# Modulated trunk layer with top-64 prompt attention, paged samples and gated branches

A Trainium2 kernel in Tile, and a series of changes to it. Each change is traced through the code, then its result is given.

The kernel carries 256 prompt tokens and 8 samples through one layer, streaming modulation items ("m") and weight items ("w") in the order of `STREAM`. SP loads each item into a raw buffer, a weight item is split into high and low F32R halves, and PE runs three matmuls for each k into a PSUM accumulator. The modulation items give `mA`, `mB` and `mG`, and `mod_piece` makes the normalized activations `hh` and `hl` piece by piece. Every `product` ends with one `tasks.run()`, which advances the `POST` generators by one tick, so the tick counts fix the order in which attention and branch work is written into the code. Tile derives the waits from tile accesses and lends out the slots of each tag: 6 for `big`, 12 for `w`, and 3, 3 and 2 for the PSUM tags.

## The inputs

The reference program's inputs, by name, type and shape:

~~~text
x_prompt: float32 [1, 256, 2048]
x_sample: float32 [8, 1, 2048]
c_prompt: float32 [1, 2048]
c_sample: float32 [8, 2048]
cache_k: float32 [1, 20, 128, 4, 128]
cache_v: float32 [1, 20, 128, 4, 128]
cache_kidx: float32 [1, 20, 128, 64]
state_conv: float32 [1, 8, 3, 2048]
state_h: float32 [1, 8, 2048]
page_table: int32 [8, 2]
w_mod: float32 [1, 2048, 6144]
b_mod: float32 [1, 6144]
g_pre: float32 [1, 2048]
w_in: float32 [1, 2048, 22608]
g_v: float32 [1, 2048]
w_s: float32 [1, 8, 128, 128]
b_s: float32 [1, 8, 128]
w_conv: float32 [1, 4, 2048]
b_conv: float32 [1, 2048]
w_rg_a: float32 [1, 16, 128, 128]
b_rg_a: float32 [1, 2048]
w_rg_x: float32 [1, 16, 128, 128]
b_rg_x: float32 [1, 2048]
lam: float32 [1, 2048]
w_pa: float32 [1, 2048, 2048]
w_pb: float32 [1, 2048, 2048]
w_pc: float32 [1, 2048, 2048]
w_out: float32 [1, 2048, 2048]
g_post: float32 [1, 2048]
~~~

## The kernel

This version passes the check below. Parts that the changes do not touch are left out, as marked.

~~~python
from collections import defaultdict
from contextlib import ExitStack
import concourse.bass as bass
import concourse.tile as tile
from concourse import mybir
from concourse._compat import with_exitstack
F32 = mybir.dt.float32
F32R = mybir.dt.float32r
I32 = mybir.dt.int32
AF = mybir.ActivationFunctionType
OP = mybir.AluOpType
PSUM = bass.MemoryType.PSUM
P = 128
D = 2048
KB = D // P
NP = 256
NS = 8
T = NP + NS
PAGES = 2
N_PHYS = 20
KEYS = 257
EPS = 1e-6
FILL = -3.0e38
TAKEN = -3.4e38
MASKED = -1.0e30
TOPK = 64
SCALE = 128.0 ** -0.5
U, VA, ZA, XB, ZB, Q, K, V, QI, KI, WI, ZC, GM = (
    0, 2048, 4096, 6144, 8192, 10240, 12288, 12800, 13312, 14336, 14400, 14416, 16464)
ORDER = [("ki", 0)]
ORDER += [("k", j) for j in range(4)] + [("v", j) for j in range(4)] + [("qi", j) for j in range(8)]
ORDER += [("va", j) for j in range(KB)] + [("q", j) for j in range(KB)] + [("zc", j) for j in range(KB)]
ORDER += [x for j in range(KB) for x in (("g2", j), ("pc", j))]
ORDER += [x for j in range(KB) for x in (("u", j), ("za", j))]
ORDER += [x for j in range(KB) for x in (("g0", j), ("pa", j))]
ORDER += [x for j in range(KB) for x in (("xb", j), ("zb", j), ("g1", j - 1)) if x[1] >= 0]
ORDER += [("g1", KB - 1)] + [("pb", j) for j in range(KB)] + [("out", j) for j in range(KB)]
EARLY = 32
PIECES = [(0, 1), (1, 1), (2, 2), (4, 4), (8, 4), (12, 4)]
FOLLOW = [[(0, 0, 1), (8, 0, 1), (16, 0, 1)],
          [(0, 1, 1), (24, 0, 2), (8, 1, 1), (28, 0, 2), (16, 1, 1)]]
FOLLOW += [[(j, k0, nk) for j in range(0, EARLY, 8 // nk)] for k0, nk in PIECES[2:]]
GATES = [(0, 8), (8, 8)]
NRAW = 6
AHEAD = 2
NEAR = 60
CUT = 2
MOD_BY = 22
BATCH = [1, 2, 2, 4, 4, 4, 4, 4]
def _mods():
    out, off = [], 0
    for width in [256 * nk for _, nk in PIECES] + [128 * nk for _, nk in GATES]:
        per = max(1, 1024 // width)
        out.append([])
        for k in range(0, KB, per):
            out[-1].append((width, list(range(k, k + per)), off))
            off += width * per * P
    return out
MODS = _mods()
def _stream():
    items, n = [("m", 0, i) for i in range(len(MODS[0]))], 0
    for q, units in enumerate(FOLLOW):
        ms = [("m", q + 1, i) for i in range(len(MODS[q + 1]))] if q + 1 < len(PIECES) else []
        done = 0
        for x, (j, k0, nk) in enumerate(units):
            while done < len(ms) and (x == 2 if q == 0 else done * MOD_BY * len(units) <= x * EARLY * len(ms)):
                items.append(ms[done])
                done += 1
            items.append(("w", n, [(t, k0, nk) for t in range(j, j + 8 // nk)]))
            n += 1
        assert done == len(ms)
    gate = [("m", q, i) for q in range(len(PIECES), len(MODS)) for i in range(len(MODS[q]))]
    units = 0
    for j in range(EARLY, len(ORDER)):
        for k0 in (0, 8):
            items.append(("w", n, [(j, k0, 8)]))
            n += 1
            if gate and ORDER[j][0] in ("u", "za", "g0", "pa"):
                if units % 16 in (2, 4, 6, 8):
                    items.append(gate.pop(0))
                units += 1
    assert not gate
    return items
STREAM = _stream()
C_GPRE, C_GV, C_GPOST, C_BMOD, C_BCONV, C_WCONV, C_BA, C_BX, C_LAM, C_SH, C_SC, C_END = (
    0, 16, 32, 48, 96, 112, 176, 192, 208, 224, 352, 736)
class Tasks:
    def __init__(self):
        self.at = defaultdict(list)
        self.now = 0
    def spawn(self, gen, delay=1):
        self.at[self.now + delay].append(gen)
    def run(self):
        for gen in self.at.pop(self.now, []):
            d = next(gen, None)
            if d is not None:
                self.at[self.now + d].append(gen)
        self.now += 1
    def drain(self):
        while self.at:
            self.run()
@with_exitstack
def trunk_kernel(ctx: ExitStack, tc: tile.TileContext, a: dict, o: dict):
    nc = tc.nc
    act, dve, pool, pe, sp = nc.scalar, nc.vector, nc.gpsimd, nc.tensor, nc.sync
    const = ctx.enter_context(tc.tile_pool(name="const", bufs=1))
    big = ctx.enter_context(tc.tile_pool(name="big", bufs=6))
    wpool = ctx.enter_context(tc.tile_pool(name="wpool", bufs=1))
    work = ctx.enter_context(tc.tile_pool(name="work", bufs=1))
    ps = ctx.enter_context(tc.tile_pool(name="ps", bufs=1, space=PSUM))
    phase = ExitStack()
    ctx.enter_context(tc.manual_schedule())
    def slot(name, dt=F32, shape=(P, KB, T)):
        return big.tile(list(shape), dt, name=name, tag="big")
    def w(name, n=T, dt=F32):
        return work.tile([P, n], dt, name=name, tag="w", bufs=12)
    def acc(name):
        return ps.tile([P, 512], F32, name=name, tag="acc", bufs=3)
    def pss(name):
        return ps.tile([P, 512], F32, name=name, tag="s", bufs=3)
    def pst(name):
        return ps.tile([P, 512], F32, name=name, tag="t", bufs=2)
# ... lines 123 to 128 left out
    ct = const.tile([P, KB, 9], F32, name="ct")
    sp.dma_start(ct.rearrange("p k r -> p (k r)"), a["cT"])
    par = const.tile([P, C_END], F32, name="par")
    cpad = const.tile([P, KB, 32], F32, name="cpad")
    pool.memset(cpad, 0.0)
    ones = const.tile([P, P], F32, name="ones")
# ... lines 135 to 140 left out
    ident = const.tile([P, P], F32, name="ident")
    dve.tensor_scalar(ident, jp, 0.0, None, op0=OP.is_equal)
    def prm(c, k, n=1):
        return par[:, c + k:c + k + n]
    mA = const.tile([P, KB, 9], F32, name="mA")
    mB = const.tile([P, KB, 9], F32, name="mB")
    mG = const.tile([P, KB, 9], F32, name="mG")
    bsc1 = const.tile([P, KB], F32, name="bsc1")
    hb = const.tile([P, 2 * KB], F32, name="hb")
    sqacc = const.tile([P, T], F32, name="sqacc")
    vsr = const.tile([P, KB, NS], F32, name="vsr")
    rowc = const.tile([P, 16], F32, name="rowc")
    xs = const.tile([P, KB, NS], F32, name="xs")
# ... lines 154 to 160 left out
    cp = phase.enter_context(tc.tile_pool(name="attn", bufs=1))
    def ctile(name, shape, dt=F32, bufs=1):
        return cp.tile(list(shape), dt, name=name, tag=name, bufs=bufs)
# ... lines 164 to 184 left out
    RAW = {}
    S = {}
    rawx = slot("rawx", shape=(P, 4, 8 * P))
    free = {"w": [wpool.tile([P, 8 * P], F32, name=f"raw{n}") for n in range(NRAW)],
            "m": [wpool.tile([P, 8 * P], F32, name=f"rawm{n}") for n in range(4)]}
# ... lines 190 to 194 left out
    def next_load(now):
        while resting and resting[0][0] < now:
            r = resting.pop(0)[1]
            if ahead["m"] and (ahead["m"][0] <= lent or not any(r is x for x in extra)):
                free["m"].append(r)
        if ahead["m"] and ahead["m"][0] > lent:
            free["m"] = [x for x in free["m"] if not any(x is y for y in extra)]
        return min((ahead[x][0] for x in "wm" if ahead[x] and free[x]), default=None)
    def load(i):
        it = items[i]
        ahead[it[0]].pop(0)
        r = RAW[i] = free[it[0]].pop(0)
        if it[0] == "m":
            width, ks, off = MODS[it[1]][it[2]]
            n = width * len(ks)
            sp.dma_start(r[:, :n], bass.AP(tensor=a["wmod"].tensor, offset=off, ap=[[n, P], [1, n]]))
        else:
            sp.dma_start(r, a["wall"][it[1]])
    def used(i):
        r = RAW.pop(i)
        if items[i][0] == "m":
            resting.append((units[0], r))
        else:
            free["w"].append(r)
        return r
    NEAR = 60
    SPLIT = {}
    n_split = [0]
    todo = []
    def split_plan(n=AHEAD):
        if ahead["w"] and ahead["w"][0] <= NEAR:
            n = min(n, 1)
        while len(SPLIT) <= n:
# ... lines 228 to 234 left out
            wh = wpool.tile([P, 8 * P], F32R, name="wh", tag="wh", bufs=AHEAD + 1)
            wl = wpool.tile([P, 8 * P], F32R, name="wl", tag="wl", bufs=AHEAD + 1)
# ... lines 237 to 239 left out
    def split_high(n=0):
        i, wh, _, c = todo[n]
        copy(wh[:, c], RAW[i][:, c])
    def split_low():
        i, wh, wl, c = todo.pop(0)
        sub(wl[:, c], RAW[i][:, c], f32(wh[:, c]))
        if c.stop == 8 * P:
            used(i)
    def split_some(n=None):
        for _ in range(len(todo) if n is None else min(n, len(todo))):
            split_high()
            split_low()
    def rstd(out, x, more=None):
        n = out.shape[1]
        v, t = w("nv")[:, 0:n], w("nt")[:, 0:n]
        dve.tensor_scalar(v, x, 1.0 / D, EPS, op0=OP.mult, op1=OP.add)
        if more is not None:
            stt(v, more, 1.0 / D, v, OP.mult, OP.add)
        act.activation(out, v, AF.Sqrt)
        dve.reciprocal(out, out)
        mul(t, out, out)
        stt(t, t, -0.5, v, OP.mult, OP.mult)
        stt(out, t, 1.5, out, OP.add, OP.mult)
    def rstd_rows(sums):
        p = pss("rsP")
        for c, lo in enumerate((0, P, T - P)):
            for i, x in enumerate(sums):
                pe.matmul(p[:, c:c + 1], x[:, lo:lo + P], ones[:, 0:1], start=i == 0, stop=i == len(sums) - 1,
                          skip_group_check=True)
        r, dg = w("rr")[:, 0:3], w("dg")
        rstd(r, p[:, 0:3])
        dve.tensor_scalar(dg[:, 0:P], ident, r[:, 0:1], None, op0=OP.mult)
        dve.tensor_scalar(dg[:, P:NP], ident, r[:, 1:2], None, op0=OP.mult)
        dve.tensor_scalar(dg[:, NP:T], ident[:, P - NS:P], r[:, 2:3], None, op0=OP.mult)
        yield
        p = pss("rbP")
        pe.matmul(p[:, 0:T], ones, dg, start=True, stop=True)
        yield p[:, 0:T]
    xr = slot("xr")
    for i in range(4):
        sp.dma_start(xr[:, 4 * i:4 * i + 4, :], a["xT"][:, 4 * i:4 * i + 4, :])
    while (i := next_load(0)) is not None:
        load(i)
        if i == 1:
            sp.dma_start(par[:, 0:C_SH], a["par"][:, 0:C_SH])
    sp.dma_start(par[:, C_SH:C_END], a["par"][:, C_SH:C_END])
    sp.dma_start(pti, bass.AP(tensor=a["pt"].tensor, offset=0, ap=[[0, P], [1, 16]]))
    act.activation(w("warm")[:, 0:1], ones[:, 0:1], AF.Sqrt)
    sums = [sqacc, w("sqacc2")]
    for k in range(KB):
        s = w("xsq")
        act.activation(sums[k] if k < 2 else s, xr[:, k, :], AF.Square)
        if k > 1:
            add(sums[k % 2], sums[k % 2], s)
    def norm_x():
        add(sqacc, sums[0], sums[1])
        rows = rstd_rows([sqacc])
        next(rows)
        yield
        S["r"] = next(rows)
        yield
        copy(sqacc, S["r"])
        S["r"] = sqacc
    norm = norm_x()
    pool.tensor_copy(xs, xr[:, :, NP:T])
    dve.tensor_scalar(bsc1, prm(C_BMOD, KB, KB), 1.0, None, op0=OP.add)
    dve.tensor_scalar(hb, prm(C_BA, 0, 2 * KB), 0.5, None, op0=OP.mult)
    hh = slot("hh", F32R)
    hl = slot("hl", F32R)
    part = [slot("part0"), slot("part1")]
    tasks = Tasks()
    MOD = {}
    held = []
    done_h = set()
    def groups_of(q):
        width = MODS[q][0][0]
        groups = min(4, width // P)
        return groups, width // groups
    def mod_products(q, m, r):
        width, ks, _ = MODS[q][m]
        groups, n = groups_of(q)
        if m == 0:
            MOD[q] = pst("pmod")
        for x, k in enumerate(ks):
            for g in range(groups):
                c = x * width + g * n
                pe.matmul(MOD[q][32 * g:32 * g + 32, 0:n], cpad[:, k, :], r[:, c:c + n],
                          start=k == 0, stop=k == KB - 1, skip_group_check=True)
    def mod_item(i):
        _, q, m = items[i]
        held.append(i)
        if len(held) < BATCH[q]:
            return
        for x in held:
            mod_products(q, items[x][2], used(x))
        held.clear()
        if m == len(MODS[q]) - 1:
            if q == 0:
                piece = mod_piece(q)
                next(piece)
                next(norm)
                split_plan(0)
                split_high(0)
                for _ in piece:
                    pass
                for n in range(1, CUT):
                    split_high(n)
                for n in range(CUT):
                    split_low()
                next(norm, None)
            elif q < len(PIECES):
                tasks.spawn(mod_piece(q), 0)
                if q == len(PIECES) - 1:
                    tasks.spawn(gather_kix(), 0)
            else:
                tasks.spawn(mod_gate(q - len(PIECES)), 1)
    def mod_turn(q, ms):
        groups, n = groups_of(q)
        r = 32 * groups
        pt = pss("modT")
        for b in range(n // P):
            pe.transpose(pt[:, b * P:b * P + r], ms[0:r, b * P:(b + 1) * P], ident[0:r, 0:r])
        return pt[:, 0:n].rearrange("p (b g r) -> p b g r", b=n // P, g=4)
    def mod_rows(q):
        groups, n = groups_of(q)
        ms = w("ms")
        copy(ms[0:32 * groups, 0:n], MOD.pop(q)[0:32 * groups, 0:n])
        return ms
    def by_k(x, g):
        return x.rearrange("p (g b) r -> p b g r", g=g)
    def by_k1(x, g):
        b = x.shape[1] // g
        return x.rearrange("p (g b) -> p b g", g=g)[:, :, :, None].to_broadcast([P, b, g, 9])
    def mod_piece(q):
        k0, nk = PIECES[q]
        ms = mod_rows(q)
        yield 1
        pt = mod_turn(q, ms)
        ks = slice(k0, k0 + nk)
        g = groups_of(q)[0] // 2
        add(by_k(mB[:, ks, :], g), pt[:, :, 0:g, 0:9], by_k1(prm(C_BMOD, k0, nk), g))
        add(by_k(mA[:, ks, :], g), pt[:, :, g:2 * g, 0:9], by_k1(bsc1[:, ks], g))
        mul(mA[:, ks, :], mA[:, ks, :], prm(C_GPRE, k0, nk)[:, :, None].to_broadcast([P, nk, 9]))
        r = S["r"]
        ts, samples = {}, w("hsm")[:, 0:nk * NS].rearrange("p (k b) -> p k b", k=nk)
        for k in range(k0, k0 + nk + 1):
            if k < k0 + nk:
                t = ts[k] = w("h_")
                stt(t[:, 0:NP], xr[:, k, 0:NP], mA[:, k, 0:1], r[:, 0:NP], OP.mult, OP.mult)
                act.activation(hh[:, k, 0:NP], t[:, 0:NP], AF.Identity, bias=mB[:, k, 0:1])
                if k == k0:
                    mul(samples, xr[:, ks, NP:T], mA[:, ks, 1:9])
                    mul(samples, samples, r[:, None, NP:T].to_broadcast([P, nk, NS]))
                    add(samples, samples, mB[:, ks, 1:9])
                    copy(hh[:, ks, NP:T], samples)
            if k > k0:
                stt(hl[:, k - 1, 0:NP], ts[k - 1][:, 0:NP], mB[:, k - 1, 0:1], f32(hh[:, k - 1, 0:NP]), OP.add,
                    OP.subtract)
                if k == k0 + 1:
                    sub(hl[:, ks, NP:T], samples, f32(hh[:, ks, NP:T]))
                done_h.add(k - 1)
            yield 1
    def mod_gate(q):
        k0, nk = GATES[q]
        ms = mod_rows(len(PIECES) + q)
        yield 1
        pt = mod_turn(len(PIECES) + q, ms)
        ks = slice(k0, k0 + nk)
        add(by_k(mG[:, ks, :], 4), pt[:, :, :, 0:9], by_k1(prm(C_BMOD, 2 * KB + k0, nk), 4))
        mul(mG[:, ks, :], mG[:, ks, :], prm(C_GPOST, k0, nk)[:, :, None].to_broadcast([P, nk, 9]))
    def gather_kix():
        S["pages"] = nc.values_load_multi_w_load_instructions(
            pti[0:1, :], engines=[mybir.EngineType.SP], min_val=0, max_val=N_PHYS - 1,
            skip_runtime_bounds_check_because="a page table holds pages of the caches")[1]
        kix = S["kix"] = slot("kix", shape=(P, NS, KEYS))
        for i in range(NS * PAGES):
            b, g = divmod(i, PAGES)
            sp.dma_start(kix[:, b, g * P:(g + 1) * P], a["cidx"][bass.ds(S["pages"][i] * P, P), :])
            yield 1
    kT = ctile("kT", [P, 4, T])
    vn = ctile("vn", [P, 2, 512])
    vsb = ctile("vsb", [P, 512])
    wiT = ctile("wiT", [16, T])
    kiT = ctile("kiT", [P, T])
    wn = ctile("wn", [P, 2, 16])
    wsel = ctile("wsel", [P, NS])
    score = ctile("score", [P, 384])
    bias = ctile("bias", [P, 384])
    rs = ctile("rs", [P, 2 * KEYS])
    ss, biasr = rs[0:NS, 0:KEYS], rs[:, KEYS:2 * KEYS]
    vs8 = rs[0:NS, 0:512]
    kih, kil = (ctile(name, [P, NP], F32R) for name in ("kih", "kil"))
    def at(name, n=384, bufs=4):
        return cp.tile([P, n], F32, name=name, tag="at", bufs=bufs)
    def post_ki(j, src):
        copy(wiT, src[0:16])
        copy(kiT[64:P, :], src[64:P])
        sp.dma_start(kiT[0:64, :], kiT[64:P, :])
        act.dma_start(o["ki"], kiT[64:P, :])
        pool.tensor_copy(S["kix"][64:P, :, 256], kiT[64:P, NP:T])
        yield 1
        p = pst("wiP")
        for c in range(2):
            pe.transpose(p[:, c * 16:c * 16 + 16], wiT[:, c * P:(c + 1) * P], ident[0:16, 0:16])
        pe.matmul(p[:, 32:32 + NS], rep.rearrange("p b h -> p (b h)"), wiT[:, NP:T], start=True, stop=True,
                  skip_group_check=True)
        dve.tensor_scalar(wn.rearrange("p c h -> p (c h)"), p[:, 0:32], 1.0 / 32, None, op0=OP.mult)
        stt(wsel, p[:, 32:32 + NS], 1.0 / 32, blk, OP.mult, OP.mult)
        yield 2
        copy(kih, kiT[:, 0:NP])
        sub(kil, kiT[:, 0:NP], f32(kih))
        pool.tensor_copy(S["kix"][0:64, :, 256], kiT[0:64, NP:T])
    def post_k(j, src):
        copy(kT[:, j, :], src)
        if j == 3:
            act.dma_start(o["k"], kT)
        return
        yield
    def post_v(j, src):
        vt = w("vt")
        copy(vt, src)
        act.dma_start(o["v"][j], vt)
        yield 1
        p = pst("vP")
        for c in range(2):
            pe.transpose(p[:, c * P:(c + 1) * P], vt[:, c * P:(c + 1) * P], ident)
        pe.transpose(p[0:NS, 256:384], vt[:, NP:T], ident)
        dve.tensor_copy(vn[:, :, j * P:(j + 1) * P], p[:, 0:256].rearrange("p (c d) -> p c d", c=2))
        dve.tensor_copy(vs8[:, j * P:(j + 1) * P], p[0:NS, 256:384])
        if j == 3:
            yield 2
            p = pst("vsP")
            pe.matmul(p, sel.rearrange("b c r -> b (c r)"), vs8, start=True, stop=True)
            copy(vsb, p)
    def post_qi(j, src):
        qs = src[:, NP:T].rearrange("p (c s) -> p c s", c=4)
        for e in range(2):
            for s in range(2):
                pool.tensor_copy(qipad[64 * e:64 * e + 64, :, 48 * s + 2 * j + e],
                                 qs[64 * e:64 * e + 64, :, s])
        qq = [w("qq", n=NP, dt=F32R) for _ in range(2)]
        for e in range(2):
            h, g = slice(64 * e, 64 * e + 64), slice(64 - 64 * e, P - 64 * e)
            copy(qq[e][h], src[h, 0:NP])
            pool.tensor_tensor(qq[e][g], src[h, 0:NP], f32(qq[e][h]), OP.subtract)
        yield 2
        lg = [pss("lgP") for _ in range(2)]
        for e in range(2):
            for lo, hi in ((0, P), (P, NP)):
                for x in (kih, kil):
                    pe.matmul(lg[e][:, lo:lo + hi], qq[e][:, lo:hi], x[:, 0:hi], start=x is kih, stop=x is kil,
                              skip_group_check=True)
        for e in range(2):
            r = at("relu")
            act.activation(r, lg[e][:, 0:384], AF.Relu)
            hd = 2 * j + e
            for c, (lo, hi) in enumerate(((0, P), (P, 384))):
                if hd == 0:
                    dve.tensor_scalar(score[:, lo:hi], r[:, lo:hi], wn[:, c, 0:1], None, op0=OP.mult)
                else:
                    stt(score[:, lo:hi], r[:, lo:hi], wn[:, c, hd:hd + 1], score[:, lo:hi], OP.mult, OP.add)
        if j == 7:
            tasks.spawn(top_k(), 1)
    def causal(x, fill):
        pool.affine_select(x[:, 0:P], x[:, 0:P], [[-1, P]], OP.is_ge, fill, base=0, channel_multiplier=1)
        pool.affine_select(x[:, P:384], x[:, P:384], [[-1, NP]], OP.is_ge, fill, base=P, channel_multiplier=1)
    def top_k():
        causal(score, FILL)
        p = pss("slP")
        for s in range(2):
            for c in range(4):
                b = 2 * c + s
                pe.matmul(p[32 * c:32 * c + 32, 0:KEYS], qipad[:, c, 32 * s:32 * s + 32], S["kix"][:, b, :],
                          start=s == 0, stop=s == 1, skip_group_check=True)
        sr = at("srelu")
        act.activation(sr[:, 0:KEYS], p[:, 0:KEYS], AF.Relu)
        yield 1
        p = pst("ssP")
        pe.matmul(p[0:NS, 0:KEYS], wsel, sr[:, 0:KEYS], start=True, stop=True)
        copy(ss, p[0:NS, 0:KEYS])
        mx = [ctile(f"mx{i}", [P, 8]) for i in range(3)]
        for r in range(TOPK // 8):
# ... lines 522 to 524 left out
            yield 2
        dve.tensor_scalar(bias, score, -3.35e38, MASKED, op0=OP.is_gt, op1=OP.mult)
        causal(bias, MASKED)
        S["gkv"] = [slot(f"gkv{i}", shape=(P, NS, 2, 2, P)) for i in range(2)]
# ... lines 529 to 541 left out
    def post_va(j, src):
# ... lines 543 to 548 left out
        if j == 0:
            pool.tensor_copy(sqacc, s)
        else:
            pool.tensor_tensor(sqacc, sqacc, s, OP.add)
        pool.tensor_copy(vsr[:, j, :], g[:, NP:T])
        yield 2
        p = pst("vaP")
        for c in range(2):
            pe.transpose(p[:, c * P:(c + 1) * P], g[:, c * P:(c + 1) * P], ident)
        copy(S["vA"][:, :, j * P:(j + 1) * P], p[:, 0:256].rearrange("p (c d) -> p c d", c=2))
        if j == KB - 1:
            yield 56
            p = pst("vnP")
            for c in range(2):
                pe.matmul(p[:, c:c + 1], sqacc[:, c * P:(c + 1) * P], ones[:, 0:1], start=True, stop=True,
                          skip_group_check=True)
            pe.matmul(p[:, 2:2 + NS], ones, sqacc[:, NP:T], start=True, stop=True, skip_group_check=True)
            r = const.tile([P, 10], F32, name="vrs")
            rstd(r, p[:, 0:10])
# ... lines 568 to 570 left out
            yield 1
            mul(vsr, vsr, r[:, None, 2:10].to_broadcast([P, KB, NS]))
            mul(vsr, vsr, prm(C_GV, 0, KB)[:, :, None].to_broadcast([P, KB, NS]))
            sp.dma_start(o["gv"], vsr)
    def post_q(h, src):
        n, hh4 = divmod(h, 4)
        if h == 0:
            S["oc"] = slot("oc")
        qt = w("qt")
        copy(qt, src)
        qs = qt[:, NP:T].rearrange("p (c s) -> p c s", c=4)
        for s in range(2):
            dve.tensor_copy(qpad[n % 2][:, :, 36 * s + hh4], qs[:, :, s])
        if hh4 == 3:
            tasks.spawn(sample(n), 8 if n == 2 else 3)
        yield 1
        p = pss("sP")
        pe.matmul(p[:, 0:P], qt[:, 0:P], kT[:, n, 0:P], start=True, stop=True, skip_group_check=True)
        pe.matmul(p[:, P:384], qt[:, P:NP], kT[:, n, 0:NP], start=True, stop=True, skip_group_check=True)
        yield 1
        e = at("e")
        m = softmax(e, [(p[:, 0:P], bias[:, 0:P], 0, P), (p[:, P:384], bias[:, P:384], P, 384)])
        yield 2
        p = pst("pT")
        for i in range(3):
            pe.transpose(p[:, i * P:(i + 1) * P], e[:, i * P:(i + 1) * P], ident)
        et = at("et")
        copy(et, p[:, 0:384])
        yield 2
        p = pst("oP")
        pe.matmul(p[:, 0:NP], vn[:, 0, n * P:(n + 1) * P], et[:, 0:NP], start=True, stop=False,
                  skip_group_check=True)
        pe.matmul(p[:, P:NP], vn[:, 1, n * P:(n + 1) * P], et[:, NP:384], start=False, stop=True,
                  skip_group_check=True)
        copy(S["oc"][:, h, 0:NP], p[:, 0:NP])
    def softmax(e, parts):
        m = ctile("sm", [P, 8], bufs=4)
        for i, (s, b, lo, hi) in enumerate(parts):
            dve.tensor_tensor_reduce(out=e[:, lo:hi], in0=s, in1=b, op0=OP.add, op1=OP.max, scale=1.0,
                                     scalar=FILL, accum_out=m[:, i:i + 1])
        k = len(parts)
        dve.tensor_scalar(m[:, 2:2 + k], m[:, 0:k], -SCALE, None, op0=OP.mult)
        for i, (s, b, lo, hi) in enumerate(parts):
            act.activation(e[:, lo:hi], e[:, lo:hi], AF.Exp, bias=m[:, 2 + i:3 + i], scale=SCALE,
                           accum_out=m[:, 4 + i:5 + i])
        dve.reciprocal(m[:, 6:6 + k], m[:, 4:4 + k])
        for i, (s, b, lo, hi) in enumerate(parts):
            dve.tensor_scalar(e[:, lo:hi], e[:, lo:hi], m[:, 6 + i:7 + i], None, op0=OP.mult)
    def gather(pair):
        for i in range(NS * PAGES):
            half, page = divmod(i, NS)
            sp.dma_start(S["gkv"][half][:, page].rearrange("p w n x -> p (w n x)"),
                         a["ckv"][pair, bass.ds(S["pages"][i] * P, P), :])
            if i % 2:
                yield 1
    def sample(n):
        gkv = S["gkv"]
        h = n % 2
        yield 1
        p = pss("ssP")
        for s in range(2):
            for c in range(4):
                b = 2 * c + s
                pe.matmul(p[32 * c:32 * c + 32, 0:NP], qpad[n % 2][:, c, 32 * s:32 * s + 32],
                          gkv[b // 4][:, PAGES * (b % 4):PAGES * (b % 4) + PAGES, 0, h, :], start=s == 0, stop=s == 1,
                          skip_group_check=True)
        for s in range(2):
            for c in range(4):
                b = NP + 2 * c + s
                pe.matmul(p[32 * c:32 * c + 32, NP:KEYS], qpad[n % 2][:, c, 32 * s:32 * s + 32],
                          kT[:, n, b:b + 1], start=False, stop=s == 1, skip_group_check=True)
        yield 1
        e = at("se")
        softmax(e, [(p[:, 0:KEYS], biasr, 0, KEYS)])
        yield 1
        p = pst("spT")
        for i in range(2):
            pe.transpose(p[:, i * P:(i + 1) * P], e[:, i * P:(i + 1) * P], ident)
        pv = p[:, 0:256].rearrange("p (g c x) -> p g c x", g=2, c=4)
        for s in range(2):
            dve.tensor_copy(ppad[n % 2][:, :, :, 36 * s:36 * s + 4], pv[:, :, :, 4 * s:4 * s + 4])
        yield 1
        p = pst("soP")
        first = True
        for s in range(2):
            for g in range(PAGES):
                for c in range(4):
                    pe.matmul(p[32 * c:32 * c + 32, 0:P], ppad[n % 2][:, g, c, 32 * s:32 * s + 32],
                              gkv[c // 2][:, (2 * c + s) % 4 * PAGES + g, 1, h, :], start=first, stop=s == 1 and g == 1,
                              skip_group_check=True)
                first = False
        if n == 1:
            tasks.spawn(gather(1), 1)
        so = at("so")
        stt(so[:, 0:P], vsb[:, n * P:(n + 1) * P], e[:, 256:257], p[:, 0:P], OP.mult, OP.add)
        yield 1
        p = pst("soT")
        pe.transpose(p[:, 0:P], so[:, 0:P], ident)
        for h in range(4):
            dve.tensor_copy(S["oc"][:, 4 * n + h, NP:T].rearrange("p (c s) -> p c s", c=4),
                            p[:, 0:P].rearrange("p (c s h) -> p c s h", c=4, s=8)[:, :, 0:2, h])
    def hi_lo(j, x, scale=1.0, pair=None):
        ah, al = pair or (S["ah"], S["al"])
        copy(ah[:, j, :], x, scale)
        if scale == 1.0:
            sub(al[:, j, :], x, f32(ah[:, j, :]))
        else:
            stt(al[:, j, :], x, scale, f32(ah[:, j, :]), OP.mult, OP.subtract)
    def operands(j):
        if j == 0:
            S["ah"] = slot("ah", F32R)
            S["al"] = slot("al", F32R)
    def silu2(src):
        t = w("tz")
        act.activation(t, src, AF.Tanh, scale=0.5)
        d = w("dz")
        stt(d, t, 1.0, src, OP.add, OP.mult)
        return d
    def post_zc(j, src):
        d = silu2(src)
        if j < 8:
            yield 8 - j
        operands(j)
        x = w("xc_")
        stt(x, S["oc"][:, j, :], 0.5, d, OP.mult, OP.mult)
        hi_lo(j, x)
    G = {}
    def post_g(j, src):
        t = G[j] = w("tg")
        act.activation(t, src, AF.Tanh, scale=0.5)
        return
        yield
    def post_pc(j, src):
        if j == 0:
            S["mg"] = slot("mg")
        stt(S["mg"][:, j, :], G.pop(j), 1.0, src, OP.add, OP.mult)
        return
        yield
    def post_pa(j, src):
        x = w("gp")
        stt(x, G.pop(j), 1.0, src, OP.add, OP.mult)
        pool.tensor_tensor(S["mg"][:, j, :], S["mg"][:, j, :], x, OP.add)
        return
        yield
    def post_g1(j, src):
        act.activation(S["tg"][:, j, :], src, AF.Tanh, scale=0.5)
        return
        yield
    def post_pb(j, src):
        if j == 0:
            S["mh"] = slot("mh", F32R)
            S["ml"] = slot("ml", F32R)
        x = w("gp")
        stt(x, S["tg"][:, j, :], 1.0, src, OP.add, OP.mult)
        add(x, x, S["mg"][:, j, :])
        hi_lo(j, x, 0.5, (S["mh"], S["ml"]))
        return
        yield
# ... lines 729 to 744 left out
    def post_za(j, src):
        d = silu2(src)
        x = G.pop(j)
        stt(x, x, 0.5, d, OP.mult, OP.mult)
        hi_lo(j, x)
        return
        yield
# ... lines 752 to 801 left out
    def post_zb(j, src):
        G[j] = silu2(src)
        return
        yield
# ... lines 806 to 820 left out
    POST = dict(ki=post_ki, k=post_k, v=post_v, qi=post_qi, va=post_va, q=post_q, zc=post_zc, g2=post_g, pc=post_pc,
                u=post_u, za=post_za, g0=post_g, pa=post_pa, xb=post_xb, zb=post_zb, g1=post_g1, pb=post_pb,
                out=post_out)
    def start_a():
        phase.close()
        ab = phase.enter_context(tc.tile_pool(name="branches", bufs=1))
        S["wsT"] = ab.tile([P, 8, P], F32, name="wsT")
        S["bsb"] = ab.tile([P, 8, P], F32, name="bsb")
# ... lines 829 to 833 left out
        S["tg"] = ab.tile([P, KB, T], F32, name="tg")
        S["xp"] = [ab.tile([P, 3 + T], F32, name=f"xp{i}") for i in range(3)]
        for x in S["xp"]:
            pool.memset(x[:, 0:3], 0.0)
        S["gate"] = [ab.tile([P, 2, P], F32R, name=f"wg{i}") for i in range(2)]
        S["gate"] += [ab.tile([P, T], F32R, name=f"xcs{i}") for i in range(2)]
        S["convo"] = ab.tile([P, KB, 27], F32, name="convo")
        S["hout"] = ab.tile([P, KB, 9], F32, name="hout")
        S["cl"] = ab.tile([P, KB], F32, name="cl")
        log_sigmoid(ab, S["cl"], prm(C_LAM, 0, KB))
        pool.tensor_copy(S["convo"][:, :, 3:19].rearrange("p k (j b) -> p k j b", j=2), st[:, :, 1:3, :])
        cs = S["cs"] = ab.tile([P, KB, NS], F32, name="cs")
        ct_ = ab.tile([P, KB, NS], F32, name="ct_")
        for i in range(3):
            x = ct_ if i else cs
            taps = prm(C_WCONV, i * KB, KB)[:, :, None].to_broadcast([P, KB, NS])
            pool.tensor_tensor(x, st[:, :, i, :], taps, OP.mult)
            y = x if i else prm(C_BCONV, 0, KB)[:, :, None].to_broadcast([P, KB, NS])
            pool.tensor_tensor(cs, cs, y, OP.add)
    def log_sigmoid(ab, out, x):
        t = [ab.tile([P, KB], F32, name=f"ls{i}") for i in range(4)]
        dve.tensor_scalar(t[0], x, -1.0, None, op0=OP.mult)
        dve.tensor_tensor(t[0], t[0], x, OP.min)
        act.activation(t[0], t[0], AF.Exp)
        dve.tensor_scalar(t[1], t[0], 2.0, None, op0=OP.add)
        dve.reciprocal(t[1], t[1])
        mul(t[0], t[0], t[1])
        mul(t[1], t[0], t[0])
        last = 19
        dve.tensor_scalar(t[2], t[1], 1.0 / last, 1.0 / (last - 2), op0=OP.mult, op1=OP.add)
        for d in range(last - 4, 0, -2):
            mul(t[2], t[2], t[1])
            dve.tensor_scalar(t[2], t[2], 1.0 / d, None, op0=OP.add)
        mul(t[2], t[2], t[0])
        dve.tensor_scalar(t[3], x, 0.0, 4.0, op0=OP.min, op1=OP.mult)
        stt(out, t[2], -8.0, t[3], OP.mult, OP.add)
    def start_b():
        S["wrg"] = slot("wrg", shape=(P, 2, KB, P))
        sp.dma_start(S["wrg"], a["wrg"])
    BEFORE = {("pc", 8): start_a, ("pa", 2): start_b}
    RHS = dict(pc="a", pa="a", pb="a", out="m")
    ACC = {}
    def product(j, k0, nk, wh, wl):
        kind, f = ORDER[j]
        if k0 == 0 and (kind, f) in BEFORE:
            BEFORE[kind, f]()
        early = j < EARLY
        last = k0 + nk == KB
        if early or k0 == 0:
            ACC[j] = pss("acc") if early and not last and j % 4 == 3 else acc("acc")
        c = ACC[j]
        xh, xl = {None: (hh, hl), "a": (S.get("ah"), S.get("al")), "m": (S.get("mh"), S.get("ml"))}[RHS.get(kind)]
        assert RHS.get(kind) or done_h.issuperset(range(k0, k0 + nk))
        for kk in range(nk):
            k = k0 + kk
            for n, (x, y) in enumerate(((wh, xh), (wh, xl), (wl, xh))):
                pe.matmul(c[:, 0:T], x[:, kk * P:(kk + 1) * P], y[:, k, :],
                          start=n == 0 and (kk == 0 if early else k == 0),
                          stop=n == 2 and (kk == nk - 1 if early else k == KB - 1))
        if early:
            pj = part[j // KB][:, j % KB, :]
            if k0 == 0:
                (copy if j % 2 else dve.tensor_copy)(pj, c[:, 0:T])
            elif not last:
                add(pj, c[:, 0:T], pj)
            else:
                x = w("sum")
                add(x, c[:, 0:T], pj)
                tasks.spawn(POST[kind](f, x), 1)
        elif last:
            tasks.spawn(POST[kind](f, c[:, 0:T]), 1)
        tasks.run()
    for i, it in enumerate(items):
        while (x := next_load(units[0])) is not None:
            load(x)
        if i == 1:
            next(norm)
        late = it[0] == 'w' and ORDER[it[2][0][0]][0] == "zb"
        pieces = len(it[2]) if it[0] == "w" else 0
        if i >= m0 and not late:
            split_plan()
            split_some(CUT // 2 if pieces > 2 else None)
        if it[0] == "m":
            mod_item(i)
            continue
        units[0] += 1
        wh, wl = SPLIT.pop(i)
        col = 0
        for j, k0, nk in it[2]:
            product(j, k0, nk, wh[:, col:col + nk * P], wl[:, col:col + nk * P])
            col += nk * P
            if col == 4 * P:
                split_some()
        if late:
            split_plan(AHEAD - 1)
            split_some()
    tasks.drain()
    banks = {}
    def turn(c, g):
        p = banks[c, g] = (acc if len(banks) < 3 else pss if len(banks) < 5 else pst)("oT")
        for i in range(4):
            pe.transpose(p[:, i * P:(i + 1) * P], S["o"][:, 4 * g + i, c * P:(c + 1) * P], ident)
    def sums_of(p, x):
        for c in range(2):
            pe.matmul(p[:, c:c + 1], x[:, c * P:(c + 1) * P], ones[:, 0:1], start=True, stop=True,
                      skip_group_check=True)
        pe.matmul(p[:, 2:10], ones, x[:, NP:T], start=True, stop=True, skip_group_check=True)
    p = pss("rsP")
    r = w("rr")[:, 0:10]
    turn(0, 0)
# ... lines 944 to 993 left out
    def feat(x):
        return np.moveaxis(x.reshape(x.shape[:-1] + (KB, P)), -1, 0)
# ... lines 996 to 1013 left out
OUTS = dict(yp=(NP, D), ys=(P, KB, NS), k=(P, 4, T), v=(4, P, T), ki=(64, T), conv=(P, KB, 27), h=(P, KB, 9), gv=(P, KB, NS))
def _build(nc, ins):
    a = {n: nc.dram_tensor(f"in_{n}", v.shape, mybir.dt.from_np(v.dtype), kind="ExternalInput").ap()
         for n, v in ins.items()}
    o = {n: nc.dram_tensor(f"out_{n}", s, F32, kind="ExternalOutput").ap() for n, s in OUTS.items()}
    with tile.TileContext(nc) as tc:
        trunk_kernel(tc, a, o)
def _results(r):
    import numpy as np
    yp, ys, k, v, ki, conv, h, gv = (np.asarray(r[f"out_{n}"]) for n in OUTS)
    def rows(x):
        return np.ascontiguousarray(x.transpose(2, 1, 0).reshape(x.shape[2], -1))
    kt = k.transpose(2, 1, 0)
# ... lines 1027 to 1035 left out
def kernel(**inputs):
    import numpy as np
    import concourse.bacc as bacc
    from concourse.bass_utils import run_bass_kernel_spmd
    ins = _layout({n: np.asarray(v) for n, v in inputs.items()})
    nc = bacc.Bacc("TRN2", target_bir_lowering=False, num_devices=1, dynamic_dma_scratch_size=1024)
    _build(nc, ins)
    r = run_bass_kernel_spmd(nc, [{f"in_{n}": v for n, v in ins.items()}], core_ids=[0])
    return _results(r.results[0])
~~~

## The check

Each version is built for the chip and then run in the instruction-level simulator with its race detector on. The run must end, and the outputs must be finite and agree with the reference within bounds. A version can fail by a data race (a PSUM bank conflict among them), a semaphore race, a deadlock, NaN or inf, wrong values, a read of memory that it has not written, or a refusal by the build. The simulator fills memory that was never written with NaN and refuses most reads of bytes that still belong to an earlier tile. Tile gives a tile its slot at its first write; tiles of one tag take their slots in the order in which the code first writes them, while other ready work may be reordered; a deadlock over slots is found when the kernel is built.

## Change 1, to the kernel above

~~~diff
--- before.py
+++ after.py
@@ -38,14 +38,14 @@
 EARLY = 32
 PIECES = [(0, 1), (1, 1), (2, 2), (4, 4), (8, 4), (12, 4)]
 FOLLOW = [[(0, 0, 1), (8, 0, 1), (16, 0, 1)],
-          [(0, 1, 1), (24, 0, 2), (8, 1, 1), (28, 0, 2), (16, 1, 1)]]
+          [(0, 1, 1), (8, 1, 1), (24, 0, 2), (16, 1, 1), (28, 0, 2)]]
 FOLLOW += [[(j, k0, nk) for j in range(0, EARLY, 8 // nk)] for k0, nk in PIECES[2:]]
 GATES = [(0, 8), (8, 8)]
+VISITS = [(2, 2), (0, 1, 3, 4), (0, 1, 3, 5), (0, 3, 6, 9), (0, 3, 6, 9)]
 NRAW = 6
 AHEAD = 2
 NEAR = 60
 CUT = 2
-MOD_BY = 22
 BATCH = [1, 2, 2, 4, 4, 4, 4, 4]
 def _mods():
     out, off = [], 0
@@ -63,7 +63,7 @@
         ms = [("m", q + 1, i) for i in range(len(MODS[q + 1]))] if q + 1 < len(PIECES) else []
         done = 0
         for x, (j, k0, nk) in enumerate(units):
-            while done < len(ms) and (x == 2 if q == 0 else done * MOD_BY * len(units) <= x * EARLY * len(ms)):
+            while done < len(ms) and x >= VISITS[q][done // BATCH[q + 1]]:
                 items.append(ms[done])
                 done += 1
             items.append(("w", n, [(t, k0, nk) for t in range(j, j + 8 // nk)]))
@@ -280,7 +280,7 @@
         sp.dma_start(xr[:, 4 * i:4 * i + 4, :], a["xT"][:, 4 * i:4 * i + 4, :])
     while (i := next_load(0)) is not None:
         load(i)
-        if i == 1:
+        if i == m0 - 1:
             sp.dma_start(par[:, 0:C_SH], a["par"][:, 0:C_SH])
     sp.dma_start(par[:, C_SH:C_END], a["par"][:, C_SH:C_END])
     sp.dma_start(pti, bass.AP(tensor=a["pt"].tensor, offset=0, ap=[[0, P], [1, 16]]))
@@ -301,6 +301,7 @@
         copy(sqacc, S["r"])
         S["r"] = sqacc
     norm = norm_x()
+    next(norm)
     pool.tensor_copy(xs, xr[:, :, NP:T])
     dve.tensor_scalar(bsc1, prm(C_BMOD, KB, KB), 1.0, None, op0=OP.add)
     dve.tensor_scalar(hb, prm(C_BA, 0, 2 * KB), 0.5, None, op0=OP.mult)
@@ -311,17 +312,15 @@
     MOD = {}
     held = []
     done_h = set()
-    def groups_of(q):
-        width = MODS[q][0][0]
-        groups = min(4, width // P)
-        return groups, width // groups
+    def group_of(q):
+        return MODS[q][0][0] // 4
     def mod_products(q, m, r):
         width, ks, _ = MODS[q][m]
-        groups, n = groups_of(q)
+        n = group_of(q)
         if m == 0:
             MOD[q] = pst("pmod")
         for x, k in enumerate(ks):
-            for g in range(groups):
+            for g in range(4):
                 c = x * width + g * n
                 pe.matmul(MOD[q][32 * g:32 * g + 32, 0:n], cpad[:, k, :], r[:, c:c + n],
                           start=k == 0, stop=k == KB - 1, skip_group_check=True)
@@ -354,16 +353,21 @@
             else:
                 tasks.spawn(mod_gate(q - len(PIECES)), 1)
     def mod_turn(q, ms):
-        groups, n = groups_of(q)
-        r = 32 * groups
+        n = group_of(q)
         pt = pss("modT")
+        if n < P:
+            for g in range(4):
+                f, r = slice(n * (g % 2), n * (g % 2) + n), slice(32 * g, 32 * g + 32)
+                pe.matmul(pt[f, 32 * (g // 2):32 * (g // 2) + 32], ms[r, 0:n], ident[r, r], start=True, stop=True,
+                          skip_group_check=True)
+            return pt[:, 0:64].rearrange("p (b g r) -> p b g r", b=1, g=2)
         for b in range(n // P):
-            pe.transpose(pt[:, b * P:b * P + r], ms[0:r, b * P:(b + 1) * P], ident[0:r, 0:r])
+            pe.transpose(pt[:, b * P:b * P + P], ms[:, b * P:(b + 1) * P], ident)
         return pt[:, 0:n].rearrange("p (b g r) -> p b g r", b=n // P, g=4)
     def mod_rows(q):
-        groups, n = groups_of(q)
+        n = group_of(q)
         ms = w("ms")
-        copy(ms[0:32 * groups, 0:n], MOD.pop(q)[0:32 * groups, 0:n])
+        copy(ms[:, 0:n], MOD.pop(q)[:, 0:n])
         return ms
     def by_k(x, g):
         return x.rearrange("p (g b) r -> p b g r", g=g)
@@ -376,7 +380,7 @@
         yield 1
         pt = mod_turn(q, ms)
         ks = slice(k0, k0 + nk)
-        g = groups_of(q)[0] // 2
+        g = pt.shape[2] // 2
         add(by_k(mB[:, ks, :], g), pt[:, :, 0:g, 0:9], by_k1(prm(C_BMOD, k0, nk), g))
         add(by_k(mA[:, ks, :], g), pt[:, :, g:2 * g, 0:9], by_k1(bsc1[:, ks], g))
         mul(mA[:, ks, :], mA[:, ks, :], prm(C_GPRE, k0, nk)[:, :, None].to_broadcast([P, nk, 9]))
@@ -392,6 +396,8 @@
                     mul(samples, samples, r[:, None, NP:T].to_broadcast([P, nk, NS]))
                     add(samples, samples, mB[:, ks, 1:9])
                     copy(hh[:, ks, NP:T], samples)
+            if nk == 4 and q == 3 and k > k0:
+                yield 1
             if k > k0:
                 stt(hl[:, k - 1, 0:NP], ts[k - 1][:, 0:NP], mB[:, k - 1, 0:1], f32(hh[:, k - 1, 0:NP]), OP.add,
                     OP.subtract)
@@ -880,7 +886,7 @@
         early = j < EARLY
         last = k0 + nk == KB
         if early or k0 == 0:
-            ACC[j] = pss("acc") if early and not last and j % 4 == 3 else acc("acc")
+            ACC[j] = pss("acc") if early and not last and j % 2 else acc("acc")
         c = ACC[j]
         xh, xl = {None: (hh, hl), "a": (S.get("ah"), S.get("al")), "m": (S.get("mh"), S.get("ml"))}[RHS.get(kind)]
         assert RHS.get(kind) or done_h.issuperset(range(k0, k0 + nk))
@@ -893,7 +899,7 @@
         if early:
             pj = part[j // KB][:, j % KB, :]
             if k0 == 0:
-                (copy if j % 2 else dve.tensor_copy)(pj, c[:, 0:T])
+                (copy if j % 2 or nk > 1 else dve.tensor_copy)(pj, c[:, 0:T])
             elif not last:
                 add(pj, c[:, 0:T], pj)
             else:
@@ -906,8 +912,6 @@
     for i, it in enumerate(items):
         while (x := next_load(units[0])) is not None:
             load(x)
-        if i == 1:
-            next(norm)
         late = it[0] == 'w' and ORDER[it[2][0][0]][0] == "zb"
         pieces = len(it[2]) if it[0] == "w" else 0
         if i >= m0 and not late:
~~~

The change reorders `FOLLOW`, places modulation batches by `VISITS`, moves the first `next(norm)` and a `par` load, adds a yield in `mod_piece`, takes more accumulators from `pss`, and splits narrow modulation into four groups. Two things are to be checked: whether `mod_turn`'s narrow branch puts each group where `by_k` reads it, and whether `done_h` covers every k that `product` uses.

For `q` of 0 and 1 the width is 256, so `n` is 64 and `mod_turn` takes the narrow branch. Groups 0 and 1 go to partitions 0–63 and 64–127 of columns 0–31, groups 2 and 3 to the same partitions of columns 32–63. The view with `b=1, g=2` then has shift at index 0 and scale at index 1, which is what `by_k` pairs with.

After its last batch, piece 1 needs 3 ticks of 8 products, piece 2 needs 4 of 4, piece 3 with the added yield 10 of 12, and pieces 4 and 5 need 6 of 14. `done_h` covers every k.

All four narrow matmuls write one `pss` tile of 2 KiB, one bank. Group 0 has its stationary rows at 0–31, group 2 at 64–95, and both write partitions 0–63, 32 columns each. Only group 1's matmul, on partitions 64–127, stands between them, and no wait. The Trainium skill's page "PSUM — Partial Sum Buffer" says that unordered TensorE writes from different row tiles of one tiling mode into one bank and quadrant collide. Group 2 races group 0.

Verdict: it fails with a data race.

Result: the version failed with a data race.

~~~text
PsumBankConflict: PSUM bank conflict (core 0): PE WRITE(modT_353) and the earlier PE WRITE(modT_353) both use PSUM bank 3, partitions 0-31, and nothing orders them: the earlier instruction is PE instruction #109 and engine PE is only synchronized with PE instructions through #107. PSUM collision: two Tensor Engine matmuls from different row tiles (stationary operands at SBUF partitions 0 and 64, tiling mode 32x64) write the same PSUM bank quadrant (partitions 0-63 and 0-63) without ordering. The PE array runs different row tiles of one tiling mode concurrently; on trn2 this is NRT error 1004 (PSUM_COLLISION) at 4 or more fp32 columns per matmul and silently wrong sums at 1-2 columns. Order the two with a semaphore wait, or put them on different banks. (neuron-cc's scheduler fences such pairs, in a pass concourse does not run; Tile serializes the accesses to each PSUM bank.)
[cut]
~~~

## Change 2, to the kernel above

~~~diff
--- before.py
+++ after.py
@@ -482,13 +482,13 @@
             h, g = slice(64 * e, 64 * e + 64), slice(64 - 64 * e, P - 64 * e)
             copy(qq[e][h], src[h, 0:NP])
             pool.tensor_tensor(qq[e][g], src[h, 0:NP], f32(qq[e][h]), OP.subtract)
-        yield 2
+        yield 3 if j < 7 else 2
         lg = [pss("lgP") for _ in range(2)]
         for e in range(2):
-            for lo, hi in ((0, P), (P, NP)):
-                for x in (kih, kil):
-                    pe.matmul(lg[e][:, lo:lo + hi], qq[e][:, lo:hi], x[:, 0:hi], start=x is kih, stop=x is kil,
-                              skip_group_check=True)
+            for x in (kih, kil):
+                for lo, hi in ((P, NP), (0, P)):
+                    pe.matmul(lg[e][:, lo:lo + hi], qq[e][:, lo:hi], x[:, 0:hi], start=x is kih and lo > 0,
+                              stop=x is kil, skip_group_check=True)
         for e in range(2):
             r = at("relu")
             act.activation(r, lg[e][:, 0:384], AF.Relu)
~~~

The change reorders the `lgP` matmuls in `post_qi`, keeps `start` only on the first one of each bank, and lengthens the wait before them for `j < 7`. Two things are to be checked: whether both column ranges of `lg[e]` end as the sum of their `kih` and `kil` products, and whether the last two heads' tasks update `score` in order with `lgP` slots available.

`lg[e]` is a `pss` tile of 2 KiB, one bank, and all four matmuls write 128 partitions. The first, `kih` into columns 128–383, carries `start`. By the Trainium skill's page "PSUM — Partial Sum Buffer" it clears the written bits of the whole bank over those quadrants. `kih` into columns 0–127 has no `start`, finds clear bits and overwrites. Both `kil` matmuls find set bits and add, so each range ends as the sum of its two products.

Count ticks from the first product of the last piece. The task of `j` 6 first runs in tick 16 and waits three; that of `j` 7 first runs in tick 17 and waits two. Both resume in tick 19, and `run` follows append order, so heads 12 and 13 update `score` before 14 and 15.

That tick asks for four `lgP` tiles from three slots; the last piece's accumulators use `acc`. The fourth waits for an `AF.Relu` read of `j` 6, issued earlier, which needs `j` 6's matmuls and an `at` slot that an earlier head's `score` update frees. The longer wait keeps at most three pairs of `qq` at once, six of the 12 `w` slots. No circle forms.

Verdict: it passes the check.

Result: the version passed the check.

## Change 3, to the kernel above

~~~diff
--- before.py
+++ after.py
@@ -350,7 +350,7 @@
             elif q < len(PIECES):
                 tasks.spawn(mod_piece(q), 0)
                 if q == len(PIECES) - 1:
-                    tasks.spawn(gather_kix(), 0)
+                    gather_kix()
             else:
                 tasks.spawn(mod_gate(q - len(PIECES)), 1)
     def mod_turn(q, ms):
@@ -380,23 +380,20 @@
         add(by_k(mB[:, ks, :], g), pt[:, :, 0:g, 0:9], by_k1(prm(C_BMOD, k0, nk), g))
         add(by_k(mA[:, ks, :], g), pt[:, :, g:2 * g, 0:9], by_k1(bsc1[:, ks], g))
         mul(mA[:, ks, :], mA[:, ks, :], prm(C_GPRE, k0, nk)[:, :, None].to_broadcast([P, nk, 9]))
-        r = S["r"]
-        ts, samples = {}, w("hsm")[:, 0:nk * NS].rearrange("p (k b) -> p k b", k=nk)
+        hs, samples = {}, w("hsm")[:, 0:nk * NS].rearrange("p (k b) -> p k b", k=nk)
+        mul(samples, xr[:, ks, NP:T], mA[:, ks, 1:9])
+        add(samples, samples, mB[:, ks, 1:9])
         for k in range(k0, k0 + nk + 1):
             if k < k0 + nk:
-                t = ts[k] = w("h_")
-                stt(t[:, 0:NP], xr[:, k, 0:NP], mA[:, k, 0:1], r[:, 0:NP], OP.mult, OP.mult)
-                act.activation(hh[:, k, 0:NP], t[:, 0:NP], AF.Identity, bias=mB[:, k, 0:1])
+                h = hs[k] = w("h_")
+                x, m, b = xr[:, k, 0:NP], mA[:, k, 0:1], mB[:, k, 0:1]
+                dve.tensor_scalar(h[:, 0:NP], x, m, b, op0=OP.mult, op1=OP.add)
+                act.activation(hh[:, k, 0:NP], x, AF.Identity, bias=b, scale=m)
                 if k == k0:
-                    mul(samples, xr[:, ks, NP:T], mA[:, ks, 1:9])
-                    mul(samples, samples, r[:, None, NP:T].to_broadcast([P, nk, NS]))
-                    add(samples, samples, mB[:, ks, 1:9])
                     copy(hh[:, ks, NP:T], samples)
+                    sub(hl[:, ks, NP:T], samples, f32(hh[:, ks, NP:T]))
             if k > k0:
-                stt(hl[:, k - 1, 0:NP], ts[k - 1][:, 0:NP], mB[:, k - 1, 0:1], f32(hh[:, k - 1, 0:NP]), OP.add,
-                    OP.subtract)
-                if k == k0 + 1:
-                    sub(hl[:, ks, NP:T], samples, f32(hh[:, ks, NP:T]))
+                sub(hl[:, k - 1, 0:NP], hs[k - 1][:, 0:NP], f32(hh[:, k - 1, 0:NP]))
                 done_h.add(k - 1)
             yield 1
     def mod_gate(q):
@@ -412,10 +409,11 @@
             pti[0:1, :], engines=[mybir.EngineType.SP], min_val=0, max_val=N_PHYS - 1,
             skip_runtime_bounds_check_because="a page table holds pages of the caches")[1]
         kix = S["kix"] = slot("kix", shape=(P, NS, KEYS))
-        for i in range(NS * PAGES):
-            b, g = divmod(i, PAGES)
-            sp.dma_start(kix[:, b, g * P:(g + 1) * P], a["cidx"][bass.ds(S["pages"][i] * P, P), :])
-            yield 1
+        for b in range(NS):
+            for g in range(PAGES):
+                i = b * PAGES + g
+                for h in (0, 64):
+                    sp.dma_start(kix[h:h + 64, b, g * P:(g + 1) * P], a["cidx"][bass.ds(S["pages"][i] * 64, 64), :])
     kT = ctile("kT", [P, 4, T])
     vn = ctile("vn", [P, 2, 512])
     vsb = ctile("vsb", [P, 512])
~~~

The change computes `hh` and `hl` in `mod_piece` from `xr`, `mA` and `mB` without `S["r"]`, and makes `gather_kix` issue all loads at once, each page as two 64-partition copies. Two things are to be checked: whether the normalization factor still reaches `hh` and `hl`, and whether the 64-row offsets into `cidx` match the layout in which its pages are stored.

`norm_x` still copies the per-token factor into `sqacc` and stores it as `S["r"]`. In `mod_piece`, `h` is now `x` times `m` plus `b`, the activation into `hh` uses `bias=b, scale=m`, and `samples` is built the same way. `mA` and `mB` vary by channel, or by channel and sample, and `xr` is `a["xT"]` as loaded. Nothing there reads `S["r"]`, so `hh` plus `hl` hold every token without its normalization, and all products of them inherit that, through to the prompt output.

The kernel loads page p from rows 128p to 128p+127 of `cidx`, so one page takes 128 rows, and the diff lays the array out no differently. The new copies take rows 64p to 64p+63 for both partition halves. Those rows lie in the block of page p // 2: page 2 receives rows 128–191, which are page 1's. Only page 0 gets rows of its own.

`top_k` multiplies `qipad` by these keys to form `ss`, so the samples are scored against the wrong pages, and their outputs are wrong too.

Verdict: it gives wrong values.

Result: the version gave wrong values.

~~~text
output 0 (1, 256, 2048): relative error 3.654e-02 (under 2e-2 is asked for); farthest at (0, 128, 1032): 26.70223045349121 for 18.120134353637695
output 1 (8, 1, 2048): relative error 4.884e-01 (under 2e-2 is asked for); farthest at (4, 0, 1533): 4.681520462036133 for -31.598182678222656
output 2 (1, 1, 256, 4, 128): relative error 1.559e-02 (under 2e-2 is asked for); farthest at (0, 0, 36, 0, 70): 10.999828338623047 for 11.4872465133667
output 3 (1, 1, 256, 4, 128): relative error 1.555e-02 (under 2e-2 is asked for); farthest at (0, 0, 36, 0, 45): -9.44620132446289 for -9.899432182312012
output 4 (1, 1, 256, 64): relative error 1.569e-02 (under 2e-2 is asked for); farthest at (0, 0, 25, 7): 9.651142120361328 for 9.337724685668945
[cut]
~~~

## Change 4, on top of change 2

~~~diff
--- before.py
+++ after.py
@@ -487,8 +487,8 @@
         for e in range(2):
             for x in (kih, kil):
                 for lo, hi in ((P, NP), (0, P)):
-                    pe.matmul(lg[e][:, lo:lo + hi], qq[e][:, lo:hi], x[:, 0:hi], start=x is kih and lo > 0,
-                              stop=x is kil, skip_group_check=True)
+                    pe.matmul(lg[e][:, lo:lo + hi], qq[e][:, lo:hi], x[:, 0:hi], start=x is kih, stop=x is kil,
+                              skip_group_check=True)
         for e in range(2):
             r = at("relu")
             act.activation(r, lg[e][:, 0:384], AF.Relu)
@@ -582,7 +582,7 @@
         for s in range(2):
             dve.tensor_copy(qpad[n % 2][:, :, 36 * s + hh4], qs[:, :, s])
         if hh4 == 3:
-            tasks.spawn(sample(n), 8 if n == 2 else 3)
+            tasks.spawn(sample(n), 8 if n == 2 else 4)
         yield 1
         p = pss("sP")
         pe.matmul(p[:, 0:P], qt[:, 0:P], kT[:, n, 0:P], start=True, stop=True, skip_group_check=True)
~~~

The change sets `start` on both `kih` matmuls of each `lg[e]`, keeping the reordered loops, and starts `sample(n)` one tick later for every `n` but 2. Two things are to be checked: whether each `kil` matmul adds to the `kih` product in its columns of `lg[e]`, and whether `gather(1)` has issued all its loads into `gkv` before `sample(2)` reads them.

`lg[e]` is one 2 KiB `pss` bank, and the loops issue `kih` into columns 128–383, `kih` into 0–127, then `kil` into the same two ranges. Both `kih` matmuls now carry `start`. The Trainium skill's page "PSUM — Partial Sum Buffer" says that such a matmul clears the written bits of the whole bank over its quadrants, whichever columns it writes. The second `kih` matmul therefore clears the bits that the first had set in 128–383. `kil` into 128–383 finds them clear and overwrites; `kil` into 0–127 finds its bits set and adds.

Count ticks from the first product of the last piece. `sample(1)` is spawned in tick 50 and starts in 54; its fifth step, in 58, spawns `gather(1)`, which issues two loads a tick in 59–66. `sample(2)`, spawned in 58 with delay 8, reads `gkv` in 67, after all 16 loads.

Columns 128–383 are the logits of prompt tokens 128–255, and they keep only the product with the residual `kil`. `score[:, 128:384]` and the selection in `bias` are made from that.

Verdict: it gives wrong values.

Result: the version gave wrong values.

~~~text
output 0 (1, 256, 2048): relative error 2.302e-01 (under 2e-2 is asked for); farthest at (0, 128, 1326): 30.44399642944336 for -7.018426895141602
output 1 (8, 1, 2048): relative error 1.456e-06 (under 2e-2 is asked for); farthest at (2, 0, 300): 4.339649677276611 for 4.339568614959717
output 2 (1, 1, 256, 4, 128): relative error 8.615e-07 (under 2e-2 is asked for); farthest at (0, 0, 102, 0, 67): 7.998213291168213 for 7.998193264007568
output 3 (1, 1, 256, 4, 128): relative error 8.665e-07 (under 2e-2 is asked for); farthest at (0, 0, 208, 3, 11): -7.177182674407959 for -7.177159309387207
output 4 (1, 1, 256, 64): relative error 8.685e-07 (under 2e-2 is asked for); farthest at (0, 0, 173, 27): -9.856399536132812 for -9.856377601623535
[cut]
~~~
